# A change to a kernel

A Trainium2 kernel in raw Bass. Each change is traced through the code before it is run; then its result is given, and at the end why.

## The inputs

From the reference program:

~~~python
D_MODEL = 1024
BATCH = 1
SEQ = 512
DEPTH = 1
N_ATTN_HEADS = 8
HEAD_DIM = 64
ATTN_WIDTH = N_ATTN_HEADS * HEAD_DIM
DILATED_PATTERNS = ((128, 1), (512, 4), (2048, 16))
SPAN = 128
MAX_DILATION = 16
PAD_MULT = MAX_DILATION * SPAN
LRU_WIDTH = D_MODEL // 2
N_LRU_BLOCKS = 8
LRU_BLOCK = LRU_WIDTH // N_LRU_BLOCKS
CONV_WIDTH = 4
LRU_C = 8.0
MIX_WIDTH = ATTN_WIDTH + LRU_WIDTH
IN_WIDTH = 3 * ATTN_WIDTH + 2 * LRU_WIDTH
D_FF = 4 * D_MODEL
NORM_EPS = 1e-6
D_MIX = D_MODEL
GLA_WIDTH = D_MIX // 2
S5_WIDTH = D_MIX - GLA_WIDTH
GLA_HEADS = 4
GLA_DV = GLA_WIDTH // GLA_HEADS
GLA_DK = GLA_DV // 2
GLA_LOWRANK = 16
GLA_TAU = 16.0
GLA_CHUNK = 64
S5_CH = 16
S5_GROUPS = S5_WIDTH // S5_CH
S5_STATE = 64
DT_MIN = 1e-3
DT_MAX = 1e-1
N_EXPERTS = 32
TOP_K = 4
D_FF_2 = D_MODEL
SWIGLU_ALPHA = 1.702
SWIGLU_LIMIT = 7.0
MOE_BLOCK = 128
EPS = 1e-6
Q_COLS = GLA_HEADS * GLA_DK
K_COLS = GLA_HEADS * GLA_DK
V_COLS = GLA_WIDTH
G_COLS = GLA_WIDTH
A_COLS = GLA_LOWRANK
def setup_inputs(seed=0):
    out = dict(first_inputs(seed))
    for name, value in second_inputs(seed + 1).items():
        if name != "x":
            out[name + "_2"] = value
    return out
def setup_inputs(seed=0):
    import zlib
    import numpy as np
    out = dict(_drawn_inputs(seed))
    spreads = {}
    factors = {'b_rgate': 8.0,
     'b_igate': 4.831,
     'ffn_post_g_2': 5.256,
     'gla_norm_g_2': 3.123,
     's5_lambda_re_2': 8.0,
     's5_log_dt_2': 3.152,
     's5_b_re_2': 2.979,
     's5_b_im_2': 3.029,
     's5_c_re_2': 3.108,
     's5_c_im_2': 3.003,
     's5_glu_b_2': 8.0,
     'router_b_2': 3.352,
     'exp_b_gu_2': 8.0,
     'exp_b_down_2': 8.0}
    for name, (base, spread) in spreads.items():
        noise = np.random.default_rng([zlib.crc32(name.encode()), seed]).standard_normal(out[name].shape)
        drawn = base * np.exp(spread * noise) if base else spread * noise
        out[name] = __import__('jax').numpy.asarray(drawn.astype(out[name].dtype))
    for name, factor in factors.items():
        out[name] = (out[name] * factor).astype(out[name].dtype)
    return out
~~~

## The kernel

This version passes the check below. Parts that the changes do not touch are left out, as marked.

~~~python
import math
from contextlib import ExitStack
import numpy as np
import concourse.bass as bass
from concourse import mybir
F32 = mybir.dt.float32
F32R = mybir.dt.float32r
I32 = mybir.dt.int32
U32 = mybir.dt.uint32
ALU = mybir.AluOpType
ACT = mybir.ActivationFunctionType
AX = mybir.AxisListType
P = 128
T = 512
NT = T // P
D = 1024
KD = D // P
EPS = 1e-6
HALF = 512
FF = 4 * D
# ... lines 21 to 26 stand in the diff
GH, GDK, GDV, CH = 4, 64, 128, 64
NCH = T // CH
TAU = 16.0
SG, SC, SS = 32, 16, 64
NQ = SG // 2
SL = 8
SNC = T // SL
NPOW = SL + 1
TWO_PI = 2.0 * math.pi
PI_A = 6.28125
PI_B = 0.0019350051879882812
PI_C = TWO_PI - PI_A - PI_B
ROUND = 12582912.0
PI_MAX = 3.1415925
NE, TOPK = 32, 4
SWI_ALPHA, SWI_LIMIT = 1.702, 7.0
MAX_EXTRA = (T * TOPK - 1) // P
MAX_BLOCKS = NE + MAX_EXTRA
SLOTS = (MAX_BLOCKS + 1) * P
BLK = KD * HALF
PIECE = BLK // 2
RAW, SPLIT = 6, 4
NG = PIECE // HALF
SCR = 21760
BIAS_AT = 17920
NADA = 6 * D // (4 * HALF)
VECS = [("mix_norm_pre", 8), ("mlp_norm_pre", 8), ("mix_pre_g_2", 8), ("ffn_pre_g_2", 8),
        ("mix_post_g_2", 8), ("ffn_post_g_2", 8), ("conv_w", 16), ("conv_b", 4), ("b_rgate", 4),
        ("b_igate", 4), ("lru_lambda", 4), ("b_alpha_2", 2), ("s5_glu_b_2", 4), ("c_2", 8),
        ("ada_b_2", 48)]
NVEC = sum(n for _, n in VECS)
COL = {}
for _i, (_name, _n) in enumerate(VECS):
    COL[_name] = (sum(n for _, n in VECS[:_i]), _n)
N_SMALL, N_SMALL_S5 = 8, 5
BY_POOL = (54, 56)
ST_SS, ST_R, ST_PS, ST_DEN, ST_MX = 0, 4, 8, 16, 32
ST_LAM, ST_MOD, ST_PG, ST_GR, ST_DEC = 64, 96, 112, 128, 160
ST_RDEN = 176
ST_N = 192
def bank_plan():
    turns, plan, count = [0] * 8, {}, [0]
    def give(key, bank=None):
        if bank is None:
            bank, count[0] = count[0] % 8, count[0] + 1
        plan[key] = (bank, turns[bank])
        turns[bank] += 1
    def norm(s):
        for i in range(NT):
            for h in range(2):
                give(("norm", s, i, h), 2 * i + h)
    def rows(*key):
        for i in range(NT):
            for n in range(2):
                give((*key, i, n), 2 * i + n)
    norm(1)
    keys = [(w, m) for w in ("q", "k", "v", "xr") for m in range(4)]
    keys += [("s5b", n) for n in range(8)]
    keys += [("s5k", par, q4) for par in range(2) for q4 in range(4)]
    keys += [("gr", m) for m in range(4)]
    keys += [("gate", g, m) for m in range(NL) for g in range(2)]
    for key in keys:
# ... lines 89 to 102 stand in the diff
        give(("f1", m), m % 8)
    rows("f2")
    norm(3)
    count[0] = 0
    keys = [("u", m) for m in range(4)] + [("gq", m) for m in range(4)]
    keys += [("pg", s, n) for s in range(2) for n in range(2)]
    keys += [("D", ri, q8) for q8 in range(2) for ri in range(2)] + ["a16"]
    keys += [("za", m) for m in range(2)] + [("gv", i) for i in range(NT)] + [("og", i) for i in range(NT)]
    keys += [("ke", i) for i in range(NT)] + [("gs", h) for h in range(GH)]
    keys += [("Y", par, q8) for q8 in range(2) for par in range(2)]
    keys += [("gd", pair, cp) for pair in range(2) for cp in range(2)]
    keys += [("go", i, par) for i in range(NT) for par in range(2)] + [("gt", i) for i in range(NT)]
    keys += [("glu", m) for m in range(4)]
    keys += [("pm", s, n) for s in range(2) for n in range(2)]
    for key in keys:
        give(key)
    rows("wo", 2)
    norm(4)
    for i in range(NT):
        give(("lg", i), 2 * i)
    give("rk", 1)
    give("first", 3)
    return plan
def weight_plan():
    def columns(name, c, last):
        return [(name, c, 0, None), (name, c, 1, last)]
    def rows(name, order, last):
        return [(name, c, h, last if (c, h) == (order[-1], 1) else None) for c in order for h in range(2)]
    plan = []
    for c in range(5):
        plan += columns("w_in", c, (("q", "k", "v", "xr", "gr")[c], 3))
    plan += rows("w_out", (0, 1), ("wo", 1, NT - 1, 1))
# ... lines 135 to 140 left out
def program(nc, a, out):
    plan = bank_plan()
    pieces = weight_plan()
    piece_no = {piece[:3]: n for n, piece in enumerate(pieces)}
    after_s5 = piece_no["w_out_2", 0, 0]
    with ExitStack() as ctx:
# ... lines 147 to 165 left out
        def S(name):
            if name not in sems:
                sems[name] = ctx.enter_context(nc.semaphore(name))
            return sems[name]
# ... lines 170 to 190 left out
        before = sb("before", [P, P])
        cols = sb("cols", [P, NVEC])
        post_g = sb("post_g", [P, 2, D])
        st = sb("st", [P, ST_N])
# ... lines 195 to 197 left out
        w_gate = sb("w_gate", [P, 2, NL, P])
# ... lines 199 to 204 left out
        def view(at, *shape, of=scr):
            ap = of[:, at:at + math.prod(shape)]
# ... lines 207 to 228 left out
        def part(n, low):
            if n in early:
                return spare[:, low * PIECE:(low + 1) * PIECE]
            at = (2 * slot_of(n) + low) * PIECE
            return split[:, at:at + PIECE]
# ... lines 234 to 263 left out
        att_s, att_pt, att_row = view(0, 4, T), view(2048, 2, NT, P), view(3072, T)
        qT, kT, v = view(4096, 4, T), view(6144, 4, T), view(8192, NT, T)
        xr, gr, xc = view(10240, NL, T), view(12288, NL, T), view(14336, NL, T)
        lru_a, lru_u = view(16384, NL, T), view(18432, NL, T)
# ... lines 268 to 322 left out
        def full(eng, key):
            b, turn_no = plan[key]
            eng.wait_ge(bank_full[b], turn_no + 1)
            return ps[:, b, :]
# ... lines 327 to 331 left out
        def lam(n):
            return st[:, ST_LAM + NL * n:ST_LAM + NL * (n + 1)]
# ... lines 334 to 354 left out
        def _(sp):
# ... lines 356 to 358 left out
            def load_piece(n):
# ... lines 360 to 363 left out
                else:
                    w, at = a["w_ff_in" if name == "ff_in" else name], c * HALF
                    if (name, c) == ("w_in_2", 3):
                        at += 16
                    src = w[0, h * NG * P:(h + 1) * NG * P, at:at + HALF]
# ... lines 369 to 385 left out
            def load_ada(n):
                x, k = divmod(n, KD)
# ... lines 388 to 395 left out
            for n in range(2, after_s5):
                if n == piece_no["w_out", 1, 0]:
                    sp.wait_ge(S("att_ready"), 1)
                    for row, name in enumerate(("mix_norm_post", "mlp_norm_post")):
                        sp.dma_start(post_g[:, row, :], a[name][0].partition_broadcast(P)).then_inc(S("post_in"), 16)
                    for m in range(NADA * KD):
# ... lines 402 to 433 left out
            def load_part(b, x, e, d=None):
# ... lines 435 to 437 left out
                if d is None:
                    w, at, k = a["exp_w_gu_2"], (x // 4) * D, 2 * (x % 4)
                else:
                    w, at, k = a["exp_w_down_2"], 0, 2 * d
                src = w[0, bass.ds(e, 1), k * P:(k + 2) * P, at:at + D]
# ... lines 443 to 471 left out
        def _(pool):
# ... lines 473 to 512 left out
            for q8 in range(2):
                ro = s5_dram[q8][:, PIECE:].rearrange("p (q r n) -> p q r n", q=8, r=2)
                for ri, ca in enumerate((ca_r, ca_n)):
# ... lines 516 to 555 left out
            def choose(b, tile, ready):
                pool.sem_inc(S("choose_clear"), 1)
                hot = onehot[:, :, bass.ds(b, 1)].broadcast_to([P, 2, P])
                nc.gpsimd.tensor_tensor(r32(tile[:]), over(ones[:], 1, 2), hot, ALU.mult).then_inc(S(ready), 1)
# ... lines 560 to 598 left out
        def _(act):
            step = stepper(act, "act_step")
            af = nc.scalar.activation
            def squares(s, i, dst, *ready):
                act.wait_ge(*ready)
                if i:
                    act.wait_ge(S("norm_sum"), NT * (s - 1) + i)
                r = st[:, ST_SS + i:ST_SS + i + 1]
# ... lines 607 to 614 left out
            def norm_rows(s, i):
# ... lines 616 to 619 left out
                af(dst, x_res[:, i, :], ACT.Copy, scale=st[:, ST_SS + i:ST_SS + i + 1]).then_inc(S("xn_ready"), 1)
# ... lines 621 to 667 left out
            split_high(5)
            split_high(6)
            for m in range(4):
                out_of(("v", m), af(v[:, m, :], full(act, ("v", m)), ACT.Copy))
            split_high(7)
            split_high(8)
            act.wait_ge(S("bx_ready"), 1)
            for m in range(4):
                out_of(("xr", m), af(xr[:, m, :], full(act, ("xr", m)), ACT.Copy))
            for n in range(8):
                src = full(act, ("s5b", n)).rearrange("p (a n) -> p a n", a=4)
                out_of(("s5b", n), af(inject[n], src, ACT.Copy))
            act.wait_ge(S("att_count"), 1)
            af(att_bias, cnt_t, ACT.Ln).then_inc(S("att_log"), 1)
            split_high(9)
            act.wait_ge(S("lam_ready"), 1)
            af(lam(1), lam(0), ACT.Exp, scale=-1.0).then_inc(S("lam_act"), 1)
            act.wait_ge(S("lam_ready"), 2)
            af(lam(3), lam(2), ACT.Ln).then_inc(S("lam_act"), 1)
            act.wait_ge(S("ca_stored"), 16 * 4)
            act.wait_ge(S("inject_stored"), 16 * 2)
            for m in range(4):
                out_of(("gr", m), af(gr[:, m, :], full(act, ("gr", m)), ACT.Gelu_apprx_tanh))
            for m in range(NL):
                out_of(("gate", 0, m), af(lru_a[:, m, :], full(act, ("gate", 0, m)), ACT.Sigmoid,
                                          bias=col("b_rgate", m)))
                out_of(("gate", 1, m), af(xr[:, m, :], full(act, ("gate", 1, m)), ACT.Sigmoid,
                                          bias=col("b_igate", m)))
            act.wait_ge(S("lam_ready"), 3)
            def decay(m):
                copied(act, ("gate", 0, m))
# ... lines 699 to 707 stand in the diff
                bank = full(act, ("at", i)).rearrange("p (m n) -> p m n", m=4)
                af(r32(actT[:, 0:4, i * P:(i + 1) * P]), bank, ACT.Copy).then_inc(S("at_high"), 1)
            probs(0)
# ... lines 711 to 729 stand in the diff
                if n == HEADS + 2:
# ... lines 731 to 737 stand in the diff
            def post_squares(s, i, key):
                c = [st[:, ST_PS + 2 * i + n:ST_PS + 2 * i + n + 1] for n in range(2)]
                for n in range(2):
                    bank = full(act, key(i, n))
                    step(af((junk if s == 3 else junk_2)[:, 0:HALF], bank, ACT.Square, scale=D ** -0.5, accum_out=c[n]))
                step(af(c[0], c[0], ACT.Identity, bias=eps[:, 0:1]))
                af(c[1], c[1], ACT.Sqrt, bias=c[0]).then_inc(S("post_root"), 1)
            def post_and_norm(s, key, done, n):
                after = lambda i: squares(s + 1, i, junk_2, S(done), i + 1)
                post_squares(s, 0, key)
                post_squares(s, 1, key)
                after(0)
                after(1)
                norm_rows(s + 1, 0)
                post_squares(s, 2, key)
                norm_rows(s + 1, 1)
                post_squares(s, 3, key)
                norm_high(s + 1, 0)
                norm_high(s + 1, 1)
                after(2)
                norm_rows(s + 1, 2)
                split_high(n)
                after(3)
                norm_rows(s + 1, 3)
                norm_high(s + 1, 2)
                norm_high(s + 1, 3)
            def hid_high(k):
                act.wait_ge(S("hid_ready"), k + 1)
                if k < 4:
                    used(act, early[0])
                elif k < 8:
# ... lines 769 to 839 left out
            for i in range(NT):
                for par_ in range(2):
                    bank = full(act, ("go", i, par_))
                    for hh in range(2):
                        c = ST_GR + 4 * i + 2 * par_ + hh
                        step(af(a16[:, 0:GDV], bank[:, hh * GDV:(hh + 1) * GDV], ACT.Square,
                                accum_out=st[:, c:c + 1]))
                r = st[:, ST_GR + 4 * i:ST_GR + 4 * i + 4]
                af(r, r, ACT.Sqrt, scale=1.0 / GDV, bias=eps[:, 0:1]).then_inc(S("gla_root"), 1)
            for i in range(NT):
                bank = full(act, ("gt", i)).rearrange("p (m n) -> p m n", m=4)
# ... lines 851 to 896 left out
            def turned_high(dst, ready):
# ... lines 898 to 900 left out
                ins.then_inc(S(ready), 1)
# ... lines 902 to 953 left out
            for i in range(NT):
                act.wait_ge(S("ff_ready"), i + 1)
                r = st[:, ST_SS + i:ST_SS + i + 1]
# ... lines 957 to 960 left out
        def _(dve):
# ... lines 962 to 967 left out
            def norm_inverse(s, i):
                r = st[:, ST_SS + i:ST_SS + i + 1]
# ... lines 970 to 993 left out
            def norm_rows_last(i):
                r = st[:, ST_SS + i:ST_SS + i + 1]
# ... lines 996 to 1131 left out
            mod = col("ada_b_2", 0, 6 * KD)
            by_row_x = mod.rearrange("p (x j m) -> p x m j", j=4, m=4)
            def modulation(x):
                bank = full(dve, ("mod", x)).rearrange("p (m j z) -> p m j z", m=4, j=4)[:, :, :, 0]
                out_of(("mod", x), tt(by_row_x[:, x], bank, by_row_x[:, x], ALU.add))
            def modulated_gains():
                for x in range(NADA):
                    copied(dve, ("mod", x))
                for s, name in enumerate(("mix_pre_g_2", "ffn_pre_g_2")):
                    step(stt(st[:, ST_MOD + KD * s:ST_MOD + KD * (s + 1)], mod[:, (3 * s + 1) * KD:(3 * s + 2) * KD], 1.0,
                             col(name, 0, KD), ALU.add, ALU.mult))
                for s, name in enumerate(("mix_post_g_2", "ffn_post_g_2")):
                    step(tt(st[:, ST_PG + KD * s:ST_PG + KD * (s + 1)], mod[:, (3 * s + 2) * KD:(3 * s + 3) * KD],
                            col(name, 0, KD), ALU.mult))
            lm = col("lru_lambda", 0, NL)
# ... lines 1147 to 1167 left out
                    key = ("s5k", par_, q4)
                    bank = full(dve, key)[0:SC, :].rearrange("p (q n) -> p q n", q=4)
                    out_of(key, cp(taps[0:SC, q4 // 2, par_, 4 * (q4 % 2):4 * (q4 % 2) + 4, :], bank))
            for par_ in range(2):
                for q4 in range(4):
                    copied(dve, ("s5k", par_, q4))
            dve.wait_ge(S("ca_stored"), 16 * 4)
            direct = view(14336, SG, SC)[0:SC]
            first = taps.rearrange("p e r q n -> p (e r q) n")[0:SC, :, 0:SC]
            step(tt(direct, over(ident[0:SC, 0:SC], 1, SG), over(s5_d[:], 2, SC), ALU.mult))
            tt(first, first, direct, ALU.add).then_inc(S("taps_ready"), 1)
            dve.wait_ge(S("taps_ready"), 1)
            for m in range(NL):
                copied(dve, ("xr", m))
                w = lambda t: col("conv_w", 4 * t + m)
                step(ts(xc[:, m, :], xr[:, m, :], w(CONV - 1), col("conv_b", m), ALU.mult, ALU.add))
                for t in range(CONV - 1):
                    back = CONV - 1 - t
                    ins = stt(xc[:, m, back:], xr[:, m, 0:T - back], w(t), xc[:, m, back:], ALU.mult, ALU.add)
                    if t < CONV - 2:
                        step(ins)
                ins.then_inc(S("conv_ready"), 1)
            def recurrence(m):
                copied(dve, ("gate", 1, m))
                step(tt(xr[:, m, :], xr[:, m, :], xc[:, m, :], ALU.mult))
                dve.wait_ge(S("lru_root"), m + 1)
                step(tt(lru_u[:, m, :], lru_u[:, m, :], xr[:, m, :], ALU.mult))
                step(scan(xc[:, m, :], lru_a[:, m, :], lru_u[:, m, :], 0.0, ALU.mult, ALU.add))
                copied(dve, ("gr", m))
                step(tt(xc[:, m, :], xc[:, m, :], gr[:, m, :], ALU.mult))
                step(cp(r32(actT[:, 4 + m, :]), xc[:, m, :]))
# ... lines 1199 to 1215 stand in the diff
                    out=att_s[:, h % 4, 0:keys_n], in0=bank[:, 0:keys_n], in1=bias, scale=1.0, scalar=NEG,
# ... lines 1217 to 1228 stand in the diff
            def square(m):
                lru_t = view(3584, T)
                if m:
                    dve.wait_ge(S("lru_square"), m)
                dve.wait_ge(S("lru_decay"), m + 1)
                step(tt(lru_t, lru_a[:, m, :], lru_a[:, m, :], ALU.mult))
                stt(lru_u[:, m, :], lru_t, 1.0, lru_u[:, m, :], ALU.add, ALU.mult).then_inc(S("lru_square"), 1)
            dve.wait_ge(S("taps_stored"), 16 * 2 * SL)
            for n in range(NT * HEADS):
                maximum(n)
                if n in (17, 25):
                    modulation({17: 0, 25: 1}[n])
# ... lines 1241 to 1247 stand in the diff
                    square(n - NL)
                elif n >= 12 and n % 4 == 0 and n < 28:
# ... lines 1250 to 1256 stand in the diff
            modulated_gains()
            def post(s, i, key, gain, done):
                tmp = post_tmp if s == 3 else post_tmp_2
                r = st[:, ST_PS + 2 * i + 1:ST_PS + 2 * i + 2]
                dve.wait_ge(S("post_root"), NT * (s - 1) + i + 1)
                step(nc.vector.reciprocal(r, r))
                for n in range(2):
                    half = slice(n * HALF, (n + 1) * HALF)
                    out_of(key(i, n), stt(tmp[:, n, :], ps[:, plan[key(i, n)][0], :], r, gain[:, half],
                                          ALU.mult, ALU.mult))
                for n in range(2):
                    copied(dve, key(i, n))
                tt(x_res[:, i, :], x_res[:, i, :], tmp.rearrange("p n d -> p (n d)"), ALU.add).then_inc(S(done), 1)
                dve.wait_ge(S(done), i + 1)
            def post_and_norm(s, key, post_gain, done, n, gain, shift=None):
                after = lambda i: post(s, i, key, post_gain, done)
                after(0)
                after(1)
                norm_inverse(s + 1, 0)
                norm_inverse(s + 1, 1)
                after(2)
                norm_gain(s + 1, 0, gain, shift)
                norm_gain(s + 1, 1, gain, shift)
                norm_low(s + 1, 0)
                norm_low(s + 1, 1)
                norm_inverse(s + 1, 2)
                after(3)
                split_low(n)
                norm_inverse(s + 1, 3)
                for i in (2, 3):
                    norm_gain(s + 1, i, gain, shift)
# ... lines 1288 to 1312 left out
            post_and_norm(2, lambda i, n: ("f2", i, n), post_g[:, 1, :], "x_mlp", early[1] + 1,
                          st[:, ST_MOD:ST_MOD + KD], mod[:, 0:KD])
            for s in range(2):
                for k in range(KD):
                    ins = ts(diag[s][:, k, :], ident[:], st[:, ST_PG + KD * s + k:ST_PG + KD * s + k + 1], None, ALU.mult)
# ... lines 1318 to 1368 left out
            dec = st[:, ST_DEC:ST_DEC + 2 * NCH]
# ... lines 1370 to 1380 left out
                                                            full(dve, ("gs", h))))
            for c in range(NCH - 1):
                for pair in range(2):
                    key = ("gd", pair, c % 2)
                    src = full(dve, key)[:, (c // 2) * GDV:(c // 2 + 1) * GDV]
                    if c == 0:
                        ins = cp(g_st[:, pair, 0, :], src)
                    else:
                        ins = stt(g_st[:, pair, c, :], g_st[:, pair, c - 1, :],
                                  dec[:, NCH * pair + c:NCH * pair + c + 1], src, ALU.mult, ALU.add)
                    if c >= NCH - 3:
                        out_of(key, ins)
                        copied(dve, key)
                    else:
                        step(ins)
            for i in range(NT):
                copied(dve, ("og", i))
            og_h = og.rearrange("p i (h d) -> p (i h) d", h=GH)
            step(tt(og_h, og_h, over(gla_g[:], 1, NT * GH), ALU.mult))
            for i in range(NT):
                r = st[:, ST_GR + 4 * i:ST_GR + 4 * i + 4]
                dve.wait_ge(S("gla_root"), i + 1)
                step(nc.vector.reciprocal(r, r))
                if i >= 2:
                    full(dve, ("gt", i - 2))
                for par_ in range(2):
                    bank = ps[:, plan[("go", i, par_)][0], :]
                    for hh in range(2):
                        h = 2 * hh + par_
                        ins = stt(g_row[:, i % 2, h * GDV:(h + 1) * GDV], bank[:, hh * GDV:(hh + 1) * GDV],
                                  r[:, 2 * par_ + hh:2 * par_ + hh + 1], og[:, i, h * GDV:(h + 1) * GDV],
# ... lines 1412 to 1418 stand in the diff
                copied(dve, ("glu", m))
                out_m = sig[:, m % 2, :]
                in_time = out_m.rearrange("p (j c) -> p j c", j=SL)
                step(tt(out_m, yT[:, m, :], out_m, ALU.mult))
                high, low = (x[:, 4 + m, :].rearrange("p (c j) -> p j c", j=SL) for x in (actT, actL))
                step(cp(r32(high), in_time))
                tt(r32(low), in_time, high, ALU.subtract).then_inc(S("s5_out"), 1)
            for n, row in enumerate((gain_row, shift_row)):
                for h in range(2):
                    out_of(("pm", n, h), cp(row[:, h * HALF:(h + 1) * HALF], full(dve, ("pm", n, h))))
            dve.wait_ge(S("bias_high"), 1)
            for par_ in range(2):
                rows = slice(SS * par_ + NE, SS * (par_ + 1))
                tt(r32(bias_hl[rows, 0:2, :]), bias_gu[rows].rearrange("p (b n) -> p b n", b=2), bias_hl[rows, 0:2, :],
                   ALU.subtract)
                ins = tt(r32(bias_hl[rows, 2, :]), bias_dn[rows], bias_hl[rows, 2, :], ALU.subtract)
            ins.then_inc(S("bias_low"), 1)
            dve.wait_ge(S("router_high"), 1)
            tt(r32(router_hl[:, :, NE:]), router_w[:], router_hl[:, :, 0:NE], ALU.subtract).then_inc(S("router_low"), 1)
            cp(tok_f, tok_id[:])
            cp(slots_f[:, 0:SNC], step_f[:])
            ts(slots_f[:, SNC:], step_f[:], float(SNC), None, ALU.add)
            for n in range(2):
                for h in range(2):
                    copied(dve, ("pm", n, h))
            for n in range(BY_POOL[1], len(pieces)):
                split_low(n)
            last = lambda i: post(3, i, lambda i, n: ("wo", 2, i, n), post_g[:, 0, :], "x_mix2")
            def last_rows(i):
                norm_inverse(4, i)
                norm_rows_last(i)
# ... lines 1450 to 1527 left out
            def turned_low(dst, high, ready):
# ... lines 1529 to 1531 left out
                ins.then_inc(S(ready), 1)
# ... lines 1533 to 1583 left out
            for i in range(NT + 1):
# ... lines 1585 to 1592 left out
                if i:
                    r, row = st[:, ST_SS + i - 1:ST_SS + i], ff[:, i - 1, :]
# ... lines 1595 to 1600 left out
        def _(pe):
# ... lines 1602 to 1627 left out
            def by_column(name, c, keys, tokens=False):
                banks = {}
                for h in range(2):
                    w = tuple(parts(name, c, h))
                    for g in range(NG):
                        k = NG * h + g
                        for m, key in enumerate(keys):
                            if k == 0:
                                banks[m] = take(key)
                            tile = slice(m * P, (m + 1) * P)
                            if tokens:
                                stat, mov = [r32(x[:, k, tile]) for x in (actT, actL)], [x[:, g, :] for x in w]
                            else:
                                stat, mov = [x[:, g, tile] for x in w], [r32(x[:, k, :]) for x in (actT, actL)]
                            ins = three(banks[m], stat, mov, k == 0, k == KD - 1)
                            if k == KD - 1:
                                done(key, ins)
                    if h == 0:
                        ins.then_inc(S("split_used"), 1)
            def first_column(name, c, keys, s):
                w = [tuple(parts(name, c, 0))]
                for th in range(2):
                    pe.wait_ge(S("norm_low"), NT * (s - 1) + 2 * th + 2)
                    time = slice(th * T // 2, (th + 1) * T // 2)
                    for k in range(KD):
                        if th == 0 and k == NG:
                            w.append(tuple(parts(name, c, 1)))
                        for m, key in enumerate(keys):
                            bank = take(key) if th + k == 0 else ps[:, plan[key][0], :]
                            ins = three(bank[:, time], [x[:, k % NG, m * P:(m + 1) * P] for x in w[k // NG]],
                                        [r32(x[:, k, time]) for x in (actT, actL)], k == 0, k == KD - 1)
                            if th and k == KD - 1:
                                done(key, ins)
                        if th and k == NG - 1:
                            ins.then_inc(S("split_used"), 1)
                        if not th and s > 1 and k in (1, 6):
# ... lines 1664 to 1670 stand in the diff
                        banks[i, n] = take(key(i, n))
                    tile = slice(i * P, (i + 1) * P)
                    return three(banks[i, n], [r32(x[:, tile]) for x in left(k)], [x[:, g, :] for x in w],
                                 k == 4 * order[0], k == 4 * order[-1] + 3)
                def tile_product(c, h, i, w):
                    if c == order[0] and h == 0:
                        first_ready(i)
                    if c == order[-1] and h == 0:
                        ready(i)
                    for n in range(2):
                        for kk in range(2):
                            ins = product(i, n, 4 * c + 2 * h + kk, w, 2 * kk + n)
                        if (c, h) == (order[-1], 1):
                            done(key(i, n), ins)
# ... lines 1685 to 1691 stand in the diff
                w = [tuple(parts(name, c, 0))]
                for h, i in ((0, 0), (0, 1), (1, 0), (1, 1), (0, 2), (1, 2), (0, 3), (1, 3)):
                    if h == len(w):
                        w.append(tuple(parts(name, c, 1)))
                    ins = tile_product(c, h, i, w[h])
                    if (h, i) == (0, NT - 1):
                        ins.then_inc(S("split_used"), 1)
                        transposes(s + 1, 0)
                transposes(s + 1, 1)
            pe.wait_ge(S("constants"), 1)
            for i in range(NT - 1):
                transposes(1, i)
            first_column("w_in", 0, [("q", m) for m in range(4)], 1)
            by_column("w_in", 1, [("k", m) for m in range(4)])
            by_column("w_in", 2, [("v", i) for i in range(NT)], tokens=True)
            by_column("w_in", 3, [("xr", m) for m in range(4)])
            pe.wait_ge(S("bx_ready"), 1)
            for n in range(8):
                bank = take(("s5b", n))
                for x in range(4):
                    q, ri = divmod(4 * n + x, 2)
                    src = (bx_r, bx_i)[ri][:, q].rearrange("p j h -> p (j h)")
                    ins = nc.tensor.transpose(bank[:, x * P:(x + 1) * P], src, ident[:])
                done(("s5b", n), ins)
            for par_ in range(2):
                half = slice(SS * par_, SS * (par_ + 1))
                for q4 in range(4):
                    bank = take(("s5k", par_, q4))
                    for x in range(4):
                        q = 4 * q4 + x
                        o = bank[0:SC, x * P:(x + 1) * P]
                        mm(o, bb_r[half, q, :], ca_r[half, q, 0:SL, :].rearrange("p t h -> p (t h)"),
                           start=True, stop=False)
                        ins = mm(o, bb_i[half, q, :], ca_n[half, q, 0:SL, :].rearrange("p t h -> p (t h)"),
                                 start=False, stop=True)
                    done(("s5k", par_, q4), ins)
            by_column("w_in", 4, [("gr", m) for m in range(4)])
            for m in range(NL):
                pe.wait_ge(S("conv_ready"), m + 1)
                for g in range(2):
                    done(("gate", g, m), mm(take(("gate", g, m)), w_gate[:, g, m, :], xc[:, m, :], start=True, stop=True))
            for m in range(4):
                copied(pe, ("q", m))
# ... lines 1735 to 1753 stand in the diff
                    ins = mm(o[:, h * DH:(h + 1) * DH], att_pt[:, h % 2, j, :], v[:, j, h * DH:(h + 1) * DH],
                             start=(j == 0), stop=(j == i))
                if h == HEADS - 1:
                    done(("o", i), ins)
            def turn_rows(i):
                copied(pe, ("o", i))
                bank = take(("at", i))
                for m in range(4):
                    ins = nc.tensor.transpose(bank[:, m * P:(m + 1) * P], att_row[:, m * P:(m + 1) * P], ident[:])
                done(("at", i), ins)
            def modulate(x, k):
                n = KD * x + k
                pe.wait_ge(S(f"x_or_ada_in{n % 4}"), 16 * (n // 4 + 2))
                bank = take(("ada", x)) if k == 0 else ps[:, 3, :]
                for j in range(4):
                    ins = mm(bank[32 * j:32 * (j + 1), :], silu_rep[:, k, :], ada_w(n)[:, j * HALF:(j + 1) * HALF],
                             start=(k == 0), stop=(k == KD - 1))
                    if j == 3:
                        ins.then_inc(S("ada_used"), 1)
                if k == KD - 1:
                    pe.wait_ge(S("ada_used"), n + 1)
                    pe.sem_inc(bank_full[plan["ada", x][0]], 1)
            def turn_modulation(x):
                copied(pe, ("ada", x))
                bank = take(("mod", x))
                for m in range(4):
# ... lines 1780 to 1807 stand in the diff
            def hid_k(k):
                pe.wait_ge(S("hid_split"), k + 1)
                return hid_part(k, 0), hid_part(k, 1)
            by_row("ff_out", range(8), lambda i, n: ("f2", i, n), hid_k, 2, lambda i: None,
                   lambda i: None)
            first_column("w_in_2", 3, [("u", m) for m in range(4)], 3)
            by_column("w_in_2", 0, [("gq", m) for m in range(4)])
            for s in range(2):
                pe.wait_ge(S("diag_ready"), s + 1)
                for n in range(2):
                    bank = take(("pg", s, n))
                    for k in range(4):
                        ins = mm(bank[:, k * P:(k + 1) * P], ones[:], diag[s][:, 4 * n + k, :], start=True, stop=True)
                    done(("pg", s, n), ins)
            pe.wait_ge(S("inject_in"), 16)
            pe.wait_ge(S("u_in"), 16 * SL)
            for q8 in range(2):
                for ri in range(2):
                    bank = take(("D", ri, q8))
                    for x in range(8):
                        for par_ in range(2):
                            q = 8 * q8 + x
                            half = slice(SS * par_, SS * (par_ + 1))
                            ins = mm(bank[half, x * SNC:(x + 1) * SNC], s5_in[:, q, ri, half], s5_u[:, 2 * q + par_, :],
                                     start=True, stop=True)
                    done(("D", ri, q8), ins)
            bank = take("a16")
            pe.wait_ge(S("a16_low"), 1)
            for k in range(KD):
                ins = three(bank[0:16, :], [r32(wa_hl[:, n, k, :]) for n in range(2)], [r32(x[:, k, :]) for x in (actT, actL)],
                            k == 0, k == KD - 1)
# ... lines 1839 to 1906 left out
            for i in range(NT):
                copied(pe, ("go", i, 0))
                copied(pe, ("go", i, 1))
                bank = take(("gt", i))
                for m in range(4):
                    ins = nc.tensor.transpose(bank[:, m * P:(m + 1) * P], g_row[:, i % 2, m * P:(m + 1) * P], ident[:])
                done(("gt", i), ins)
# ... lines 1914 to 1928 left out
            by_row("w_out_2", (0, 1), lambda i, n: ("wo", 2, i, n), act_k, 3, lambda i: copied(pe, ("gt", i)),
# ... lines 1930 to 2022 left out
def laid_out(inputs):
# ... lines 2024 to 2038 left out
    for name in ("w_rgate", "w_igate"):
        w = np.asarray(inputs[name])[0]
        n = w.shape[1]
        two = np.zeros((P, NL, P), w.dtype)
# ... lines 2043 to 2057 left out
~~~

## The check

Each version is built for the chip and then run in the instruction-level simulator with its race detector on. The run must end, and the outputs must be finite and agree with the reference within bounds. A version can fail by a data race, a semaphore race, a deadlock, NaN or inf, wrong values, a read of memory that it has not written, or a refusal by the build. The simulator fills memory that was never written with NaN and refuses most reads of bytes that still belong to an earlier tile.

## Change 1, to the kernel above

~~~diff
--- before.py
+++ after.py
@@ -21,6 +21,9 @@
 NF = FF // P
 HEADS, DH = 8, 64
 NEG = -1.0e30
+TILES = (3, 2, 0, 1)
+def head(n):
+    return TILES[n // HEADS], n % HEADS
 LRU_C = 8.0
 CONV = 4
 NL = 4
@@ -89,14 +92,14 @@
         give(key)
     for x in range(NADA):
         give(("ada", x), 3)
-    for i in range(NT):
+    for r, i in enumerate(TILES):
         give(("o", i), 7)
         for h in range(HEADS):
-            give(("s", i, h), (HEADS * i + h) % 3)
+            give(("s", i, h), (HEADS * r + h) % 3)
             give(("pt", i, h), 4 + h % 2)
         give(("at", i), 6)
-        if i < NADA:
-            give(("mod", i), 6)
+        if r < NADA:
+            give(("mod", r), 6)
     rows("wo", 1)
     norm(2)
     for m in range(NF):
@@ -699,9 +702,9 @@
                 step(af(lru_u[:, m, :], lru_a[:, m, :], ACT.Tanh, scale=lam(1)[:, m:m + 1]))
                 af(lru_a[:, m, :], lru_a[:, m, :], ACT.Exp, scale=lam(0)[:, m:m + 1]).then_inc(S("lru_decay"), 1)
             def probs(n):
-                i, h = divmod(n, HEADS)
+                i, h = head(n)
                 act.wait_ge(S("att_max"), n + 1)
-                s_row, d = att_s[:, h % 4, 0:(i + 1) * P], ST_DEN + 8 * (i % 2) + h
+                s_row, d = att_s[:, h % 4, 0:(i + 1) * P], ST_DEN + 8 * (n // HEADS % 2) + h
                 af(s_row, s_row, ACT.Exp, bias=st[:, ST_MX + 8 + h:ST_MX + 9 + h], accum_out=st[:, d:d + 1])\
                     .then_inc(S("att_exp"), 1)
             def rows_high(i):
@@ -711,19 +714,19 @@
             for n in range(NT * HEADS):
                 if n + 1 < NT * HEADS:
                     probs(n + 1)
-                if n % 10 == 8:
-                    x = n // 10
+                if n % 9 == KD and n < 9 * NADA:
+                    x = n // 9
                     if x:
                         full(act, ("mod", x - 1))
                     out_of(("ada", x), af(mod_row, full(act, ("ada", x)), ACT.Copy))
-                i, h = divmod(n, HEADS)
+                i, h = head(n)
                 out_of(("pt", i, h), af(att_pt[:, h % 2, 0:i + 1, :],
                                         full(act, ("pt", i, h))[:, 0:(i + 1) * P].rearrange("p (j n) -> p j n", n=P),
                                         ACT.Copy))
                 if n < NL:
                     decay(n)
                 if n >= HEADS and n % HEADS == 2:
-                    rows_high(n // HEADS - 1)
+                    rows_high(TILES[n // HEADS - 1])
                 if n in (28, 29):
                     act.wait_ge(S("ada_used"), NADA * KD)
                     split_high(n - 18)
@@ -731,7 +734,7 @@
                     for m in range(NL):
                         act.wait_ge(S("lru_square"), m + 1)
                         af(lru_u[:, m, :], lru_u[:, m, :], ACT.Sqrt).then_inc(S("lru_root"), 1)
-            rows_high(NT - 1)
+            rows_high(TILES[-1])
             split_high(12)
             split_high(13)
             split_high(early[0])
@@ -1199,17 +1202,17 @@
                 tt(r32(actL[:, 4 + m, :]), xc[:, m, :], actT[:, 4 + m, :], ALU.subtract).then_inc(S("rec_ready"), 1)
             mx, nmx = st[:, ST_MX:ST_MX + 8], st[:, ST_MX + 8:ST_MX + 16]
             rden = st[:, ST_RDEN:ST_RDEN + 8]
-            def low_parts(name, i):
+            def low_parts(name, i, count):
                 tile, key = slice(i * P, (i + 1) * P), (name, i)
-                dve.wait_ge(S(f"{name}_high"), i + 1)
+                dve.wait_ge(S(f"{name}_high"), count)
                 bank = ps[:, plan[key][0], :].rearrange("p (m n) -> p m n", m=4)
                 out_of(key, tt(r32(actL[:, 0:4, tile]), bank, actT[:, 0:4, tile], ALU.subtract))
             def maximum(n):
-                i, h = divmod(n, HEADS)
+                i, h = head(n)
                 keys_n = (i + 1) * P
                 bias = att_bias[:, NT - 1 - i:NT, :].rearrange("p r n -> p (r n)")
                 if n >= 4:
-                    full(dve, ("pt", *divmod(n - 4, HEADS)))
+                    full(dve, ("pt", *head(n - 4)))
                 key = ("s", i, h)
                 bank = full(dve, key)
                 out_of(key, nc.vector.tensor_tensor_reduce(
@@ -1217,12 +1220,13 @@
                     op0=ALU.add, op1=ALU.max, accum_out=mx[:, h:h + 1]))
                 copied(dve, key)
                 ts(nmx[:, h:h + 1], mx[:, h:h + 1], -1.0, None, ALU.mult).then_inc(S("att_max"), 1)
-            def divide(i):
-                den = st[:, ST_DEN + 8 * (i % 2):ST_DEN + 8 * (i % 2) + 8]
-                dve.wait_ge(S("att_exp"), HEADS * (i + 1))
+            def divide(r):
+                i = TILES[r]
+                den = st[:, ST_DEN + 8 * (r % 2):ST_DEN + 8 * (r % 2) + 8]
+                dve.wait_ge(S("att_exp"), HEADS * (r + 1))
                 step(nc.vector.reciprocal(rden, den))
-                if i:
-                    full(dve, ("at", i - 1))
+                if r:
+                    full(dve, ("at", TILES[r - 1]))
                 bank = full(dve, ("o", i))
                 out_of(("o", i), tt(att_row.rearrange("p (h d) -> p h d", h=HEADS),
                                     bank.rearrange("p (h d) -> p h d", h=HEADS), over(rden, 2, DH), ALU.mult))
@@ -1241,7 +1245,7 @@
                 if n >= HEADS and n % HEADS == 2:
                     divide(n // HEADS - 1)
                 if n >= HEADS and n % HEADS == 6:
-                    low_parts("at", n // HEADS - 1)
+                    low_parts("at", TILES[n // HEADS - 1], n // HEADS)
                 if n >= 30:
                     split_low(n - 20)
                 if NL <= n < 2 * NL:
@@ -1250,7 +1254,7 @@
                     recurrence((n - 12) // 4)
             modulation(NADA - 1)
             divide(NT - 1)
-            low_parts("at", NT - 1)
+            low_parts("at", TILES[-1], NT)
             split_low(12)
             split_low(13)
             split_low(early[0])
@@ -1412,7 +1416,7 @@
                                   ALU.mult, ALU.mult)
                     out_of(("go", i, par_), ins)
             for i in range(NT):
-                low_parts("gt", i)
+                low_parts("gt", i, i + 1)
             for n, vec in enumerate((st[:, ST_MOD + KD:ST_MOD + 2 * KD], mod[:, 3 * KD:4 * KD])):
                 tt(mod_diag[n], over(ident[:], 1, KD), over(vec, 2, P), ALU.mult).then_inc(S("mod_diag"), 1)
             for m in range(4):
@@ -1664,7 +1668,7 @@
                             transposes(s, NT - 2 if k == 1 else NT - 1)
                         if not th and s == 1 and k == 1:
                             transposes(s, NT - 1)
-            def by_row(name, order, key, left, s, first_ready, ready):
+            def by_row(name, order, key, left, s, first_ready, ready, tiles=range(NT)):
                 banks = {}
                 def product(i, n, k, w, g):
                     if k == 4 * order[0]:
@@ -1685,7 +1689,7 @@
                     return ins
                 for c, h in [(c, h) for c in order for h in range(2)][:-2]:
                     w = tuple(parts(name, c, h))
-                    for i in range(NT):
+                    for i in (tiles if (c, h) == (order[0], 0) else range(NT)):
                         ins = tile_product(c, h, i, w)
                     ins.then_inc(S("split_used"), 1)
                 c = order[-1]
@@ -1735,19 +1739,19 @@
                 copied(pe, ("k", m))
                 copied(pe, ("v", m))
             def scores(n):
-                i, h = divmod(n, HEADS)
+                i, h = head(n)
                 half, keys_n = slice(DH * (h % 2), DH * (h % 2 + 1)), (i + 1) * P
                 done(("s", i, h), mm(take(("s", i, h))[:, 0:keys_n], qT[half, h // 2, i * P:(i + 1) * P],
                                      kT[half, h // 2, 0:keys_n], start=True, stop=True))
             def turn_probs(n):
-                i, h = divmod(n, HEADS)
+                i, h = head(n)
                 pe.wait_ge(S("att_exp"), n + 1)
                 bank = take(("pt", i, h))
                 for j in range(i + 1):
                     ins = nc.tensor.transpose(bank[:, j * P:(j + 1) * P], att_s[:, h % 4, j * P:(j + 1) * P], ident[:])
                 done(("pt", i, h), ins)
             def values(n):
-                i, h = divmod(n, HEADS)
+                i, h = head(n)
                 o = take(("o", i)) if h == 0 else ps[:, 7, :]
                 copied(pe, ("pt", i, h))
                 for j in range(i + 1):
@@ -1780,28 +1784,29 @@
                     ins = nc.tensor.transpose(bank[:, m * P:(m + 1) * P], mod_row[:, m * P:(m + 1) * P], ident[:])
                 done(("mod", x), ins)
             pe.wait_ge(S("silu_c"), 1)
-            for n in range(3):
+            for n in range(2):
                 scores(n)
             for n in range(NT * HEADS):
-                if n + 3 < NT * HEADS:
+                if n % 2 == 0 and n + 2 < NT * HEADS:
+                    scores(n + 2)
                     scores(n + 3)
-                if n % 10 < KD and n < 10 * NADA:
-                    modulate(n // 10, n % 10)
+                if n % 9 < KD and n < 9 * NADA:
+                    modulate(n // 9, n % 9)
                 turn_probs(n)
                 if n:
                     values(n - 1)
                 if n >= HEADS and n % HEADS == 2:
-                    turn_rows(n // HEADS - 1)
+                    turn_rows(TILES[n // HEADS - 1])
                 if n in (16, 24, 31):
                     turn_modulation({16: 0, 24: 1, 31: 2}[n])
             values(NT * HEADS - 1)
             def attended(i):
-                if i == NT - 2:
-                    turn_rows(NT - 1)
+                if i == TILES[-2]:
+                    turn_rows(TILES[-1])
                 copied(pe, ("at", i))
             act_k = lambda k: (actT[:, k, :], actL[:, k, :])
             by_row("w_out", (0, 1), lambda i, n: ("wo", 1, i, n), act_k, 1, attended,
-                   lambda i: pe.wait_ge(S("rec_ready"), NL))
+                   lambda i: pe.wait_ge(S("rec_ready"), NL), (2, 0, 3, 1))
             first_column("ff_in", 0, [("f1", m) for m in range(4)], 2)
             for c in range(1, 8):
                 by_column("ff_in", c, [("f1", 4 * c + m) for m in range(4)])
~~~

### Trace

1. Hunks in order.
   - `TILES`, `head(n)`: map the attention counter n to (tile, head).
   - Bank plan: "o" in bank 7, "s" in (8r+h)%3, "pt" in 4+h%2, "at" and "mod" in bank 6, all given in TILES order.
   - ACT: `probs` takes `head(n)` and a denominator slot by n//8%2; the "ada" copy moves to n = 8, 17, 26; `rows_high` takes TILES entries.
   - DVE: `low_parts` gets a count for the `_high` wait; `maximum`, `divide` and the calls of "at" change index.
   - PE: `by_row` gets `tiles`; `scores`, `turn_probs` and `values` use `head`; scores go out in pairs; `modulate` runs on a period of 9; `attended` and the first w_out pass change order.

2. Is every head computed once? `head(0)`=(3,0), `head(7)`=(3,7), `head(8)`=(2,0), `head(16)`=(0,0), `head(31)`=(1,7). PE issues scores 0 and 1, then at n=0 scores 2 and 3, at n=14 scores 16 and 17, at n=28 scores 30 and 31. At n=30, `n + 2 < NT * HEADS` is false. All 32 are issued in ascending n, and the plan gives "s" bank n%3 in that same order. Each width (i+1)*128 is at most 512 fp32, one 2 KiB bank.

3. Can a paired score stall PE for ever? At n=0, score 3 takes bank 0 and needs score 0 copied by `maximum(0)`, which needs only score 0. At n=8, score 11 takes bank 2 and needs `maximum(8)`, which needs score 8 (issued at n=6) and pt 4. At n=16, score 19 needs `maximum(16)`: DVE stands before the n=17 `modulation(0)`, so no cycle. At n=18, score 21 needs `maximum(18)`, behind `modulation(0)`, whose transpose ended PE trip 16. At n=26, score 29 needs `maximum(26)`, behind `modulation(1)` at 25, fed by PE trip 24.

4. Bank 7 deserves a run, since `values(8r)` runs in PE trip 8r+1 and takes "o" of the next tile. It needs `divide(r-1)`, which DVE reaches at n=8r+2 after `maximum(8r+2)`. That requires score 8r+2 out before PE trip 8r+1 blocks. Under pairing, trip 8r is even and issues scores 8r+2 and 8r+3. For r=1: score 10 at trip 8. For r=2: score 18 at 16. For r=3: score 26 at 24. `divide` then needs `att_exp` 8r and full "o", whose last values(8r-1) ran in trip 8r. The odd trip's missing scores do not close a cycle.

5. Bank 6. The plan gives at 3, mod 0, at 2, mod 1, at 0, mod 2, at 1. PE runs `turn_rows(TILES[0])` at 10, mod 0 at 16, rows at 18, mod 1 at 24, rows at 26, mod 2 at 31, and the last rows in `attended`. The sequence agrees. Releases: `low_parts` at DVE 14, 22, 30; `modulation` at 17, 25 and after the loop. Mod 2 at PE trip 31 needs DVE 30's `low_parts`, which needs ACT's `rows_high` at n=26. None waits on PE 31.

6. Bank 3 and `mod_row`. `modulate` now covers n 0–7, 9–16, 18–25: 24 calls, index 8x+k running 0 to 23. ACT copies ada 0 at n=8 after `probs(9)`; score 9 went out at PE trip 6. PE trip 9 takes ada 1 after that copy. At ACT 17, `probs(18)` needs score 18 (PE 16) and DVE past `modulation(0)` (PE 16); `full(act, ("mod", 0))` is PE 16 as well, so mod 0's transposes have read `mod_row` before it is rewritten. PE 18 takes ada 2 after it. At ACT 26, mod 1 is full from PE 24. mod 2 is transposed at 31 after `copied(pe, ("ada", 2))`. `act.wait_ge(S("ada_used"), NADA * KD)` at 28 is met by trip 25. The load side lines are left out; their count and order do not change.

7. Does starting with the 512-wide tile overrun storage or expose a live buffer? `att_s` is 4×512 at 0, `att_pt` 2×4×128 at 2048 ending at 3072, `att_row` to 3584, then `lru_t`. Tile 3 fits each. DVE waits `taps_stored` before `maximum(0)`, and ACT waits `ca_stored` and `inject_stored` earlier. PE waits for all q, k and v copies before scores, so tile 3 has every key and value. `att_bias` is written whole by one Ln; the DVE wait for it stands in lines left out.

8. Reuse within the ring. `maximum(n)` rewrites `att_s[h % 4]` after `full(dve, ("pt", *head(n - 4)))`; 8 heads per tile keeps h%4 = n%4, even across tiles 2 to 0 (n=16 waits for pt (2,4)). The pt n-4 transposes also follow exp n-4, so `nmx[h]` from n-8 has been read. `att_pt[h % 2]` is rewritten after pt n is full, and PE issued values(n-2) before it; the Trainium skill's TensorE page states that matmuls complete in program order, so that full count covers the reads.

9. Denominators: `probs` writes ST_DEN+8*(n//8%2)+h, `divide(r)` reads ST_DEN+8*(r%2). For n=16, tile 0, slot 0; `divide(2)` reads slot 0. Rewriting slot 0 at `probs(16)` needs `att_max` 17, after DVE's `divide(0)` at 10. `att_row` is rewritten in `divide(r)` after full "at" of `TILES[r - 1]`, hence after its transposes.

10. `at_high` counts: ACT increments at 10, 18, 26 and after the loop, for tiles 3, 2, 0, 1. DVE waits for 1, 2, 3, then NT=4 on the same tiles. "gt" gets i+1, the old value. High and low therefore pair up.

11. First w_out pass in order 2, 0, 3, 1. Tile 2: at 2 copied, banks 4 and 5 after the last pt copies. Tile 0 equals `TILES[-2]`, so `turn_rows(1)` runs: it needs `divide(3)`, which follows `modulation(2)`, fed by PE 31; bank 6 is then free. Then at 0, banks 0 and 1. Tile 3 takes banks 6 and 7, after the last `low_parts` and `divide(3)`. That `low_parts` waits for `rows_high(1)`, fed by the transposes just issued. Tile 1: `copied(at, 1)`, banks 2 and 3, bank 3 freed at ACT 26. Had tile 3 come before tile 0, bank 6 would wait on rows not yet turned; the tuple avoids that. Each tile takes both banks at k=0, and later passes in `range(NT)` find them in `banks`.

12. Splits: DVE 30 waits for `split_high(10)` at ACT 28, which needs neither PE 30 nor DVE 30. Pieces 12 and 13 are split by ACT after `rows_high(1)`, and PE wants them after issuing those transposes. No loop forms. The other `by_row` calls keep `range(NT)`.

13. Nothing printed leaves a wrong index, count or cycle. The riskiest new access is tile 3's w_out product in bank 6, closed by `turn_rows(TILES[-1])` coming first at tile 0 and the take waiting for at 1. Remaining doubt lies in left-out lines that might depend on the old tile order. The forecast is a pass.

Verdict before the run: it passes the check (chance of passing: 89 in 100).

### Result

The version passed the check.

## Why change 1 passed

A near version deadlocked:

~~~text
DeadlockException: Deadlock detected!
simulate(): machine quiescent with 34 timeline(s) still parked — deadlock:
  core 0 I-1121: parked on SemWait { wait: SyncWait { sync_type: semaphore, id: 106, ant_name: Some("bank_full6"), wait_mode: sem_ge_imm, wait_value: Some(13), wait_reg: None }, receive_overhead_ns: 8 }
  core 0 I-148: parked on SemWait { wait: SyncWait { sync_type: semaphore, id: 125, ant_name: Some("split_ready"), wait_mode: sem_ge_imm, wait_value: Some(13), wait_reg: None }, receive_overhead_ns: 0 }
[cut]
~~~

From that version to this one:

~~~diff
--- before.py
+++ after.py
@@ -1807,5 +1807,5 @@
             act_k = lambda k: (actT[:, k, :], actL[:, k, :])
             by_row("w_out", (0, 1), lambda i, n: ("wo", 1, i, n), act_k, 1, attended,
-                   lambda i: pe.wait_ge(S("rec_ready"), NL), TILES)
+                   lambda i: pe.wait_ge(S("rec_ready"), NL), (2, 0, 3, 1))
             first_column("ff_in", 0, [("f1", m) for m in range(4)], 2)
             for c in range(1, 8):
~~~

The easiest place to break is the first `w_out` pass. Tile 3's product takes `("wo", 1, 3, 0)` in bank 6. The previous turn of that bank is `("at", 1)`, planned last of the attention turns. PE issues its transposes itself, in `attended`, only when `i == TILES[-2]`, that is at tile 0. The tuple `(2, 0, 3, 1)` puts tile 0 before tile 3, so PE has issued `turn_rows(1)` before it waits for bank 6.

The near version passed `TILES`, (3, 2, 0, 1). There PE calls `attended(3)`, which turns nothing, and then waits for bank 6 behind transposes later in its own stream.

The message fits by count. Bank 6 has 6 turns before attention: one of `norm(1)` and 5 of the 44 rotating keys. Then come at 3, mod 0, at 2, mod 1, at 0, mod 2 and at 1, turns 6 to 12. `full` waits for turn + 1, so `bank_full6` at 13 is the fill of `("at", 1)`. I-1121 is likely ACT in `rows_high(TILES[-1])`. The `split_ready` wait at 13 is likely downstream, since `split_high(12)` follows that call. PE's own wait is not among the printed lines.

The rule comes from the code: an in-order stream must issue the fill before it waits for that bank's release.

On a chip. No chip run of this version is shown, and a pass in the simulator leaves that open.

The trace in hindsight. The forecast was right. Step 11 decided it: "Had tile 3 come before tile 0, bank 6 would wait on rows not yet turned" is the near version's deadlock. The result settles for the simulator the slot cycles tested in steps 3, 4 and 5, and step 13's doubt about lines that might depend on the old tile order. Steps resting partly on left-out lines include 6 for the loads of the modulation weights, 7 for DVE's wait on `att_bias`, and 12 for the bodies of `split_high` and `split_low`.

To carry over. When a change reorders the tiles of a phase whose last fill is issued inside the next phase's loop, list each consumer tile's bank with its previous planned turn, and check that the same engine issues that turn's fill before the tile takes the bank.
